# A change to a kernel

A Trainium2 kernel in raw Bass. Each change is traced through the code before it is run; then its result is given, and at the end why.

## The inputs

From the reference program:

~~~python
D_MODEL = 1024
BATCH = 1
SEQ = 512
DEPTH = 2
DEC_BATCH = 8
DEC_SEQ = 4
PAST_LEN = 2048
PAGE_SIZE = 128
N_EVEN = (DEPTH + 1) // 2
N_ODD = DEPTH // 2
CONV_K = 3
EPS = 1e-6
A_WIDTH = D_MODEL // 2
B_HEADS = 8
B_KV_HEADS = 2
B_GROUP = B_HEADS // B_KV_HEADS
B_HEAD_DIM = (D_MODEL // 2) // B_HEADS
WINDOW = 128
AB_SPLITS = [A_WIDTH, 2 * A_WIDTH, 3 * A_WIDTH, 3 * A_WIDTH + B_HEADS * B_HEAD_DIM,
             3 * A_WIDTH + (B_HEADS + B_KV_HEADS) * B_HEAD_DIM]
D_IN_AB = 3 * A_WIDTH + (B_HEADS + 2 * B_KV_HEADS) * B_HEAD_DIM
D_MIX_AB = A_WIDTH + B_HEADS * B_HEAD_DIM
C_HEADS = 8
C_DK = 128
C_DV = D_MODEL // C_HEADS
C_DK_T = C_HEADS * C_DK
C_DV_T = C_HEADS * C_DV
D_IN_C = 2 * C_DK_T + 2 * C_DV_T
HGRN_CHUNK = 64
D_FF = ((8 * D_MODEL // 3 + 255) // 256) * 256
kernel_name = 'hybrid_shortconv_swa_hgrn2_convffn_step'
_drawn_inputs = setup_inputs
def setup_inputs(seed: int = 0) -> dict:
    key = jax.random.key(seed)
    ks = jax.random.split(key, 24)
    f32 = jnp.float32
    def nrm(k, shape, scale=1.0):
        return scale * jax.random.normal(k, shape, f32)
    win_buf = min(WINDOW, PAST_LEN)
    return {
        'x_prompt': nrm(ks[0], (BATCH, SEQ, D_MODEL)),
        'x_sample': nrm(ks[1], (DEC_BATCH, DEC_SEQ, D_MODEL)),
        'state_conv_a': nrm(ks[2], (N_EVEN, DEC_BATCH, CONV_K - 1, A_WIDTH)),
        'cache_swa_k': nrm(ks[3], (N_EVEN, DEC_BATCH, win_buf, B_KV_HEADS, B_HEAD_DIM)),
        'cache_swa_v': nrm(ks[4], (N_EVEN, DEC_BATCH, win_buf, B_KV_HEADS, B_HEAD_DIM)),
        'state_hgrn': nrm(ks[5], (N_ODD, DEC_BATCH, C_HEADS, C_DK, C_DV), 0.3),
        'state_ffn_conv': nrm(ks[6], (DEPTH, DEC_BATCH, CONV_K - 1, D_FF), 0.5),
        'norm_mix_pre': 1.0 + nrm(ks[7], (DEPTH, D_MODEL), 0.02),
        'norm_mix_post': 1.0 + nrm(ks[8], (DEPTH, D_MODEL), 0.02),
        'norm_ffn_pre': 1.0 + nrm(ks[9], (DEPTH, D_MODEL), 0.02),
        'norm_ffn_post': 1.0 + nrm(ks[10], (DEPTH, D_MODEL), 0.02),
        'w_in_ab': nrm(ks[11], (N_EVEN, D_MODEL, D_IN_AB), D_MODEL ** -0.5),
        'conv_a_w': nrm(ks[12], (N_EVEN, CONV_K, A_WIDTH), CONV_K ** -0.5),
        'attn_sinks': nrm(ks[13], (N_EVEN, B_HEADS)),
        'w_out_ab': nrm(ks[14], (N_EVEN, D_MIX_AB, D_MODEL), D_MIX_AB ** -0.5),
        'w_in_c': nrm(ks[15], (N_ODD, D_MODEL, D_IN_C), D_MODEL ** -0.5),
        'hgrn_lb_logits': nrm(ks[16], (DEPTH, C_DK_T)),
        'hgrn_norm_g': 1.0 + nrm(ks[17], (N_ODD, C_DV), 0.02),
        'w_out_c': nrm(ks[18], (N_ODD, C_DV_T, D_MODEL), C_DV_T ** -0.5),
        'w_ffn_up': nrm(ks[19], (DEPTH, D_MODEL, 2 * D_FF), D_MODEL ** -0.5),
        'ffn_conv_w': nrm(ks[20], (DEPTH, CONV_K, D_FF), CONV_K ** -0.5),
        'w_ffn_down': nrm(ks[21], (DEPTH, D_FF, D_MODEL), D_FF ** -0.5),
    }
def setup_inputs(seed=0):
    import zlib
    import numpy as np
    out = dict(_drawn_inputs(seed))
    spreads = {}
    factors = {'norm_ffn_post': 2.914, 'hgrn_norm_g': 5.283}
    for name, (base, spread) in spreads.items():
        noise = np.random.default_rng([zlib.crc32(name.encode()), seed]).standard_normal(out[name].shape)
        drawn = base * np.exp(spread * noise) if base else spread * noise
        out[name] = __import__('jax').numpy.asarray(drawn.astype(out[name].dtype))
    for name, factor in factors.items():
        out[name] = (out[name] * factor).astype(out[name].dtype)
    return out
~~~

## The kernel

This version passes the check below. Parts that the changes do not touch are left out, as marked.

~~~python
from contextlib import ExitStack
import numpy as np
import concourse.bass as bass
from concourse import mybir
F32 = mybir.dt.float32
F32R = mybir.dt.float32r
I32 = mybir.dt.int32
ALU = mybir.AluOpType
ACT = mybir.ActivationFunctionType
AX_X = mybir.AxisListType.X
P = 128
D = 1024
TP, NB, TS = 512, 8, 4
# ... lines 14 to 21 left out
GRP = 4
# ... lines 23 to 26 left out
CH = 128
NCH = TP // CH
# ... lines 29 to 91 left out
def build(nc, dram):
    ctx = ExitStack()
    def sb(name, shape, dt=F32, at=ctx):
        return at.enter_context(nc.sbuf_tensor(name, shape, dt))
    def bank(name):
        return ctx.enter_context(nc.psum_tensor(name, [P, 512], F32))
    def sem(name):
        return ctx.enter_context(nc.semaphore(name))
    with ctx:
# ... lines 101 to 117 left out
        with ExitStack() as at:
            h_hi = sb("h_hi", [P, KD, T], F32R, at)
            h_lo = sb("h_lo", [P, KD, T], F32R, at)
        with ExitStack() as at:
            mix = sb("mix", [P, KD, T], F32, at)
            over = sb("mix_rest", [P, KD, T], F32, at)
            with ExitStack() as a:
# ... lines 125 to 144 left out
                with ExitStack() as b:
# ... lines 146 to 149 left out
                    AT = sb("AT", [P, TP], F32, b)
                    AT_s = sb("AT_s", [NB * TS, NB * TS], F32, b)
                    Sst = sb("Sst", [P, NCH, P], F32, b)
                    vt = sb("vt", [P, NCH, P], F32, b)
                    vt_s = sb("vt_s", [NB * TS, P], F32, b)
                    v_hi_s = sb("v_hi_s", [NB * TS, P], F32R, b)
                    kt = sb("kt", [P, NCH, P], F32, b)
# ... lines 157 to 169 left out
        A = [bank(f"aux{i}") for i in range(4)]
# ... lines 171 to 212 left out
        names = ("fl_ready", "sig_ready", "ff_ready", "lf_ready", "G_ready", "eG_ready", "qG_ready",
                 "kd_diff", "kd_exp", "kd_ready", "lev_diff", "lev_exp", "lev_ready", "diag_diff", "diag_exp",
                 "diag_ready", "al_done", "al_taken", "al_copied", "u_done", "us_done", "st_ready", "oc_done",
# ... lines 216 to 218 left out
        C = {n: sem(n) for n in names}
# ... lines 220 to 267 left out
        def _(pe):
            def half(m, off, out, moving, kt_base, start, stop, tile_waits=None, ks=None, signal=1):
                n, half_, _, kts = half_of(m + off if isinstance(off, int) else m)
                slot = n % 2
                if ks is None or 0 in ks:
                    pe.wait_ge(lo_ready, m + 1 + off)
                for k in ks or range(kts):
                    cols = slice(half_ * HALF + k * P, half_ * HALF + (k + 1) * P)
                    kk_ = kt_base + k
                    if tile_waits is not None:
# ... lines 278 to 309 left out
            def stats(norm):
                for src, ready, count in ((S[2], sq_added, KD - 1), (S[1], sq_ready, KD)):
                    for t in range(2):
                        if src is S[1] and t == 0 and norm % 2:
# ... lines 314 to 316 left out
                        mm = pe.matmul(A[t][:, 0:H], ones[:], src[:, t * H:(t + 1) * H], start=src is S[2],
                                       stop=src is S[1])
                        if src is S[1]:
# ... lines 320 to 393 left out
            pe.wait_ge(set_up, 3)
            keep_warm(12)
            first_pair("in_ab", 0)
            pe.wait_ge(const_in, 48)
            for u in range(2, 18):
                pe.wait_ge(evac, u - 1)
                for e in range(2):
                    m = 2 * u + e
                    half(m, 0, u % 2, h, 4 * e, e == 0, e == 1)
                    for f in extra.get(m, []):
                        f()
            def out_phase(name, moving, norm, ready, first=0):
                for tile in range(first, KD):
                    pe.wait_ge(evac, TILE0[name] + tile - 1)
                    for e in range(2):
                        m = 2 * (UNIT0[name] + tile) + e
                        if tile == KD - 1 and e == 1:
                            last_half(m, moving, 4)
                            continue
                        half(m, 0, tile % 2, moving, 4 * e, e == 0, e == 1, ready if tile == 0 else None)
                stats(norm)
            def yb_ready(k):
                return (yb_lo, 9) if k < GRP else (g_ready, k - GRP + 1)
            out_phase("out_ab", (y_hi, y_lo), 1, yb_ready)
            def ffn(layer):
                name = f"up{layer}"
                norm = 2 + 4 * layer
                def up(i, units):
                    for u in units:
                        pe.wait_ge(evac, TILE0[name] + u - 1 + 4 * i)
                        for e in range(2):
                            half(2 * (UNIT0[name] + u) + e, 8 * i, u % 2, h, 4 * e, e == 0, e == 1)
                first_pair(name, norm)
                up(0, (2, 3))
                with pe.Fori(1, KF // 2) as i:
                    up(i, range(4))
                name = f"down{layer}"
                def down(i, peeled_first):
                    for tile in range(2):
                        pe.wait_ge(evac, TILE0[name] + tile - 1 + 2 * i)
                        for r in range(2):
                            if peeled_first and tile == 0:
                                pe.wait_ge(g_ready, CA + KF * layer + (KFH, KF)[r])
                            for e in range(2):
                                if isinstance(i, int) and i == KD // 2 - 1 and (tile, r, e) == (1, 1, 1):
                                    last_half(2 * (UNIT0[name] + 3) + 1 + 8 * i, (g_hi, g_lo), KFH + 6)
                                    continue
                                half(2 * (UNIT0[name] + 2 * tile + r) + e, 8 * i, tile, (g_hi, g_lo),
                                     KFH * r + 6 * e, r == 0 and e == 0, r == 1 and e == 1)
                down(0, True)
                with pe.Fori(1, KD // 2 - 1) as i:
                    down(i, False)
                down(KD // 2 - 1, False)
                stats(norm + 1)
            ffn(0)
            def levels(hd, which):
                b = (1, 2, 3, 0, 1)[which]
                lhs, rhs = (E2, E1) if which == 0 else (lev[which - 1], lev[which - 1])
                for c in range(NCH):
                    cs = slice(c * CH, (c + 1) * CH)
                    out, moving = A[b][:, cs], rhs[:, cs]
                    rows = CH // 2 if which == 1 else CH
                    if which:
                        out = A[b][0:rows, c * (CH // 2):(c + 1) * (CH // 2)]
                        moving = later(moving, SPANS[which - 1])
                    mm = pe.matmul(out, lhs[:, c * CH:c * CH + rows], moving, start=True, stop=True)
                mm.then_inc(C["al_done"], 1)
            def hgrn_tick(t, prev, cur):
                if prev is not None:
                    if t == 0:
                        pe.wait_ge(C["diag_ready"], 2 * prev + 2)
                        pe.wait_ge(C["v_hi"], prev + 1)
                        levels(prev, 0)
                        pe.wait_ge(C["st_ready"], prev + 1)
                        pe.matmul(A[2][0:NB * TS, 0:NB * TS], E2[:, TP:T], E1[:, TP:T], start=True, stop=True
# ... lines 469 to 475 stand in the diff
                        levels(prev, 3)
# ... lines 477 to 483 stand in the diff
                                      ).then_inc(C["us_done"], 1)
                        pe.wait_ge(C["qG_ready"], prev + 1)
                        pe.wait_ge(state0_in, 16 * prev + 16)
                        for c in range(NCH):
                            cs = slice(c * CH, (c + 1) * CH)
                            mm = pe.matmul(A[3][:, cs], vt[:, c, :], AT[:, cs], start=True, stop=c == 0)
                            if c:
                                mm = pe.matmul(A[3][:, cs], Sst[:, c - 1, :], qG[:, cs], start=False, stop=True)
                        pe.matmul(A[2][:, 0:NB * TS], vt_s[:], AT_s[:], start=True, stop=False,
                                  skip_group_check=True)
                        for b in range(NB):
                            mm = pe.matmul(A[2][:, b * TS:(b + 1) * TS], S0[:, b, :], qG[:, TP + b * TS:TP + (b + 1) * TS],
                                           start=False, stop=True, skip_group_check=True)
                        mm.then_inc(C["oc_done"], 1)
                    if t == 4:
                        pe.wait_ge(C["snew_ready"], 2 * prev + 2)
                        pe.wait_ge(C["osq_ready"], prev + 1)
                        pe.matmul(A[0][:, 0:H], ones[:], S[2][:, 0:H], start=True, stop=True)
                        pe.matmul(A[1][:, 0:H], ones[:], S[2][:, H:T], start=True, stop=True
                                  ).then_inc(C["ostat_done"], 1)
                if cur is not None:
                    if t == (6 if prev is None else 5):
                        pe.wait_ge(C["kd_ready"], cur + 1)
                        if prev is not None:
                            pe.wait_ge(C["ors_ready"], prev + 1)
                        for c in range(NCH):
                            pe.transpose(A[0][:, c * P:(c + 1) * P], kd[:, c * CH:(c + 1) * CH], ident[:])
                        pe.transpose(A[1][0:NB * TS, 0:P], kd[:, TP:T], ident[:]).then_inc(C["kdT_done"], 1)
                    if t == 6:
                        pe.wait_ge(evac, tile("in_c", 2) + 4 * cur)
                        pe.wait_ge(C["kdT_copied"], cur + 1)
                        for c in range(NCH):
                            pe.transpose(A[0][:, c * P:(c + 1) * P], vv[:, c * CH:(c + 1) * CH], ident[:])
                        pe.transpose(A[1][0:NB * TS, 0:P], vv[:, TP:T], ident[:]).then_inc(C["vcT_done"], 1)
                    if t == 7:
                        pe.wait_ge(C["vcT_copied"], cur + 1)
                        if prev is not None:
                            pe.wait_ge(C["og_ready"], prev + 1)
                        for c in range(NCH):
                            mm = pe.matmul(A[2][:, c * P:(c + 1) * P], kt[:, c, :], vt[:, c, :], start=True, stop=True)
                        mm.then_inc(C["u_done"], 1)
            def head(hd, prev, units):
                for u in units:
                    pe.wait_ge(evac, TILE0["in_c"] + u - 1 + 4 * hd)
                    for e in range(2):
                        half(2 * (UNIT0["in_c"] + u) + e, 8 * hd, u % 2, h, 4 * e, e == 0, e == 1)
                        hgrn_tick(2 * u + e, prev, hd)
            first_pair("in_c", 4)
            head(0, None, (2, 3))
            with pe.Fori(1, HEADS) as hd:
                head(hd, hd - 1, range(4))
            def yc_ready(k):
                return (C["oy_lo"], k + 1)
            m = 2 * UNIT0["out_c"]
            for u in range(2):
                pe.wait_ge(evac, TILE0["out_c"] + u - 1)
                for e in range(2):
                    for t in ((0,), (1, 2), (3,), (4,))[2 * u + e]:
                        hgrn_tick(t, HEADS - 1, None)
                    half(m + 2 * u + e, 0, u, (y_hi, y_lo), 4 * e, e == 0, False, yc_ready if u == 0 else None,
                         ks=range(4 - e), signal=int(m + 2 * u + e == m))
            for u in range(2):
                half(m + 2 * u + 1, 0, u, (y_hi, y_lo), 4, False, True, yc_ready if u == 0 else None,
                     ks=[3], signal=1 + u)
            out_phase("out_c", (y_hi, y_lo), 5, None, first=2)
            ffn(1)
        @block.scalar
        def _(act):
            step = Steps(act_step)
            def split(m, off):
                s = m + off if isinstance(off, int) else m
                if s >= 2 * UNITS:
                    return
                n, h_, kt0, kts = half_of(s)
                if h_ == 0:
# ... lines 559 to 562 left out
                act.copy(w_hi[n % 2][:, h_ * HALF:h_ * HALF + kts * P], raw[n % 4][:, cols]).then_inc(hi_ready, 1)
# ... lines 564 to 604 left out
            def probs_copied(s):
                act.wait_ge(pT_done, s + 2)
                if s < 0:
                    act.copy(pT_s[:].rearrange("p a b -> p (a b)"), A[2][:, 0:2 * P]).then_inc(pT_copied, 1)
                    act.copy(pT_n[:].rearrange("p a b -> p (a b)"), A[3][0:TS, 0:2 * P]).then_inc(pT_copied, 1)
# ... lines 610 to 612 left out
                if s < 2:
                    act.copy(pT[:, 1, :], A[3][:]).then_inc(pT_copied, 2)
                    return
                for c in range(2):
                    act.copy(pT[:, c, :], A[2 + c][:]).then_inc(pT_copied, 1)
            def attention_hi(s):
                act.wait_ge(o_done, s + 2)
                if s < 0:
                    for g in range(2):
# ... lines 622 to 624 left out
                        i_ = act.copy(dst, src.rearrange("p b (j t) -> p b j t", j=GRP))
                    i_.then_inc(yb_hi, 1)
# ... lines 627 to 629 left out
                act.copy(y_hi[r, 0:GRP, n * WIN:(n + 1) * WIN], A[2][r, :].rearrange("p (j q) -> p j q", j=GRP)
# ... lines 631 to 637 left out
            def vT(part):
                act.wait_ge(vT_done, part + 1)
                if part == 0:
                    act.copy(vtok[:].rearrange("p a b -> p (a b)"), A[2][:]).then_inc(vT_copied, 1)
                else:
                    b = slice(4 * part - 4, 4 * part)
                    act.copy(vnew[:, b, :].rearrange("p a b -> p (a b)"), A[4 - part][0:TS, :]).then_inc(vT_copied, 1)
            for m in range(1, 36):
# ... lines 646 to 656 left out
                if m >= 12 and r == 5:
                    act.wait_ge(evac, tile("in_ab", 8 + 3 * c))
                    act.copy(y_hi[:, GRP + c, :], S[0][:]).then_inc(g_hi_ready, 1)
# ... lines 660 to 705 left out
            def ffn(layer):
                name = f"up{layer}"
                def up(i, s_off, first=False):
                    for u in range(2):
                        pair = CA + KF * layer + u + 2 * i
                        for t in range(4):
# ... lines 712 to 718 left out
                                else:
                                    act.wait_ge(evac, tile(name, 2 * u) + 4 * i)
                                w = V_CONVF + (layer * 3 + 2) * KF
                                act.activation(S[1][:], S[0][:], ACT.Copy, scale=vec[:, bass.ds(w + u + 2 * i, 1)]
                                               ).then_inc(tap_ready, 1)
                            if t == 2:
                                act.wait_ge(conv_done, pair + 1)
                                act.activation(S[2][:], S[1][:], ACT.Gelu_apprx_tanh).then_inc(act_done, 1)
                            if t == 3:
                                if first and u == 0:
                                    act.wait_ge(rescaled, RESCALED[name] + 2)
                                else:
                                    act.wait_ge(evac, tile(name, 2 * u + 1) + 4 * i)
                                act.copy(g_hi[:, u + 2 * i, :], S[3][:]).then_inc(g_hi_ready, 1)
                up(0, 0, True)
                act.preload_act_table_set("gelu_apprx_tanh_and_others")
                with act.Fori(1, KF // 2 - 1) as i:
                    up(i, 0)
                up(KF // 2 - 1, 8 * (KF // 2 - 1))
                name = f"down{layer}"
                def down(i, s_off):
                    for e in range(2):
                        last = e == 1 and s_off > 0
                        for t in range(4):
                            if last and t == 3:
                                last_out(3 + 4 * layer)
                            split(2 * UNIT0[name] + 4 * e + t + 4 + s_off, 8 * i if s_off == 0 else 0)
                        if not last:
                            out_tile(tile(name, e) + 2 * i, 3 + 4 * layer, 2 * i + e, e)
                with act.Fori(0, KD // 2 - 1) as i:
                    down(i, 0)
                act.preload_act_table_set("natural_log_exp_and_others")
                down(KD // 2 - 1, 8 * (KD // 2 - 1))
                if layer == 0:
                    boundary(3, MIX_PRE, 1, "in_c")
                else:
                    boundary(7)
            ffn(0)
            act.wait_ge(C["lb_ready"], 1)
            act.activation(lb[:, 1:3, :], lb[:, 1:3, :], ACT.Exp).then_inc(C["lb_done"], 1)
            STEPS_C = 7
            def hgrn_tick(t, prev, cur):
                if prev is not None:
                    if t == 0:
                        act.wait_ge(C["gn_ready"], prev + 1)
                        step.mark(act.activation(sg[:], sg[:], ACT.Exp, scale=-1.0))
                        step.wait(act)
                        step.mark(act.activation(sg[:], sg[:], ACT.Ln, bias=1.0))
                        step.wait(act)
                        act.activation(sg[:], sg[:], ACT.Exp, scale=-1.0).then_inc(C["sg_ready"], 1)
                    if t == 3:
                        act.wait_ge(C["oc_done"], prev + 1)
                        act.activation(S[2][:, 0:TP], A[3][:], ACT.Square)
                        act.activation(S[2][:, TP:T], A[2][:, 0:NB * TS], ACT.Square).then_inc(C["osq_ready"], 1)
                        if cur is not None:
                            act.wait_ge(C["s0_scaled"], prev + 1)
                            act.dma_start(S0[:], dram["state0"][cur, :, :, :]).then_inc(state0_in, 16)
                    if t == 4:
                        act.wait_ge(C["ostat_done"], prev + 1)
                        for z in range(2):
                            step.mark(act.activation(S[3][:, z * H:(z + 1) * H], A[z][:, 0:H], ACT.Ln, bias=eps[:],
                                                       scale=1.0 / P))
                        step.wait(act)
                        act.activation(S[3][:], S[3][:], ACT.Exp, scale=-0.5).then_inc(C["ors_ready"], 1)
                        act.wait_ge(C["snew_ready"], 2 * prev + 2)
                        act.dma_start(dram["o_ss"][prev, :, :, :], Snew[:]).then_inc(state_out, 16)
                        act.dma_start(dram["o_sp"][prev, :, :], Sst[:, NCH - 1, :]).then_inc(state_out, 16)
                if cur is not None:
                    if t == 1:
                        act.wait_ge(C["fl_ready"], cur + 1)
                        step.mark(act.activation(S[0][:], S[0][:], ACT.Exp, scale=-1.0))
                        step.wait(act)
                        step.mark(act.activation(S[1][:], S[0][:], ACT.Ln, bias=1.0))
                        step.wait(act)
                        act.activation(S[1][:], S[1][:], ACT.Exp, scale=-1.0).then_inc(C["sig_ready"], 1)
                if prev is not None and t == 1:
# ... lines 795 to 810 stand in the diff
                        act.wait_ge(C["kd_diff"], cur + 1)
                        act.activation(kd[:], kd[:], ACT.Exp).then_inc(C["kd_exp"], 1)
                    if t == 5:
                        act.wait_ge(C["kdT_done"], cur + 1)
                        act.copy(kt[:].rearrange("p a b -> p (a b)"), A[0][:])
                        act.copy(kt_s[R1, :], A[1][R0, 0:P])
                        act.copy(kt_s[R0, :], A[1][R0, 0:P]).then_inc(C["kdT_hi"], 1)
                if prev is not None and t == 5:
                    act.wait_ge(C["oy_ready"], prev + 1)
                    act.copy(y_hi[:, prev, :], S[3][:]).then_inc(C["oy_hi"], 1)
                if cur is not None:
                    if 4 <= t <= 7:
                        l = t - 4
                        act.wait_ge(C["lev_diff"], 4 * cur + l + 1)
                        v = lev[l][:].rearrange("p (n a s) -> p n a s", a=2, s=SPANS[l])
                        act.activation(v[:, :, 0, :], v[:, :, 0, :], ACT.Exp, scale=-1.0)
                        act.activation(v[:, :, 1, :], v[:, :, 1, :], ACT.Exp).then_inc(C["lev_exp"], 1)
                    if t == 7:
                        act.wait_ge(state0_in, 16 * cur + 16)
                        act.wait_ge(C["eG_ready"], cur + 1)
                        if prev is not None:
                            act.wait_ge(state_out, 32 * prev + 32)
                        for b in range(NB):
                            last = TP + (b + 1) * TS - 1
                            i_ = act.activation(Snew[:, b, :], S0[:, b, :], ACT.Copy, scale=eG[:, last:last + 1])
                        i_.then_inc(C["s0_scaled"], 1)
                    if t == 6:
                        act.wait_ge(C["diag_diff"], cur + 1)
                        act.activation(E1[:], E2[:], ACT.Exp)
                        act.activation(E2[:], E2[:], ACT.Exp, scale=-1.0).then_inc(C["diag_exp"], 1)
                        act.wait_ge(C["vcT_done"], cur + 1)
                        act.copy(vt[:].rearrange("p a b -> p (a b)"), A[0][:])
                        act.copy(vt_s[:], A[1][R0, 0:P]).then_inc(C["vcT_copied"], 1)
                        step.mark(act.copy(v_hi_s[:], A[1][R0, 0:P]))
                        step.wait(act)
                        act.copy(v3_s[R2, :], v_hi_s[:])
                        act.copy(v3_s[R0, :], v_hi_s[:]).then_inc(C["v_hi"], 1)
            def head(hd, prev, s_off):
                for t in range(8):
                    for q in halves_at(t, prev is None):
                        split(2 * UNIT0["in_c"] + q + s_off, 8 * hd if s_off == 0 else 0)
                    if isinstance(hd, int) and hd == 0 and t == 1:
                        norm_root(4, rstd)
                    hgrn_tick(t, prev, hd)
            head(0, None, 0)
            base = step.n
            with act.Fori(1, HEADS - 1) as hd:
                step.n = base + STEPS_C * (hd - 1)
                head(hd, hd - 1, 0)
            step.n = base + STEPS_C * (HEADS - 2)
            head(HEADS - 1, HEADS - 2, 8 * (HEADS - 1))
            assert step.n == base + STEPS_C * (HEADS - 1), step.n - base
            for t in range(6):
                hgrn_tick(t, HEADS - 1, None)
            out_phase("out_c", 5)
            boundary(5, FFN_PRE, 1, "up1")
            act.wait_ge(state_out, 32 * HEADS)
            ffn(1)
        @block.vector
        def _(dve):
            step = Steps(dve_step)
            def split(m, off):
                s = m + off if isinstance(off, int) else m
                if s >= 2 * UNITS:
                    return
                n, h_, kt0, kts = half_of(s)
                dve.wait_ge(hi_ready, m + 1 + off)
                cols, to = slice(kt0 * P, (kt0 + kts) * P), slice(h_ * HALF, h_ * HALF + kts * P)
                dve.tensor_tensor(w_lo[n % 2][:, to], raw[n % 4][:, cols], w_hi[n % 2][:, to], ALU.subtract
                                  ).then_inc(lo_ready, 1)
            def col(c, k):
                return vec[:, c + k:c + k + 1] if isinstance(k, int) else vec[:, bass.ds(k + c, 1)]
            def h_lo_tile(pre, k, c):
                dve.wait_ge(h_hi_ready, KD * pre + 1 + k)
                dve.scalar_tensor_tensor(h_lo[:, k, :], x[:, k, :], col(c, k), h_hi[:, k, :], ALU.mult, ALU.subtract
                                         ).then_inc(h_ready, 1)
# ... lines 887 to 965 left out
            def attention_lo(s):
                dve.wait_ge(yb_hi, s + 2)
                if s < 0:
                    for g in range(2):
# ... lines 970 to 973 left out
                        i_ = dve.tensor_tensor(lo, src, hi, ALU.subtract)
                    i_.then_inc(yb_lo, 1)
# ... lines 976 to 1083 left out
                                first_unit(t)
                                continue
                            for q in halves_at(t, first and u == 0):
                                split(2 * UNIT0[name] + 4 * u + q + s_off, 8 * i if s_off == 0 else 0)
                            if t == 1:
                                dve.wait_ge(half_done, 2 * UNIT0[name] + 4 * u + 2 + 8 * i)
                                dve.wait_ge(sp_ready, pair)
                                dve.tensor_tensor(tok2(S[0][:]), acc_v[0], tok2(rstd[:]), ALU.mult).then_inc(evac, 1)
                            if t == 2:
                                conv(S[0], col(w, j), col(w + KF, j), pair, pair)
                            if t == 3:
                                dve.wait_ge(half_done, 2 * UNIT0[name] + 4 * u + 4 + 8 * i)
                                dve.wait_ge(gate_ready, pair + CA + 1)
                                dve.tensor_tensor(tok2(S[3][:]), acc_v[1], tok2(S[2][:]), ALU.mult).then_inc(evac, 1)
                                dve.wait_ge(g_hi_ready, pair + 1)
                                dve.tensor_tensor(g_lo[:, j, :], S[3][:], g_hi[:, j, :], ALU.subtract
                                                  ).then_inc(g_ready, 1)
                base = step.n
                up(0, 0, True)
                per = step.n - base
                base = step.n
                with dve.Fori(1, KF // 2 - 1) as i:
                    step.n = base + per * (i - 1)
                    up(i, 0)
                step.n = base + per * (KF // 2 - 2)
                up(KF // 2 - 1, 8 * (KF // 2 - 1))
                name = f"down{layer}"
                def down(i, s_off):
                    for e in range(2):
                        for t in range(4):
                            if t == 3 and e == 1 and s_off > 0:
                                last_out(2 * UNIT0[name] + 8 + s_off, 2 + 2 * layer)
                            elif t == 3:
                                out_tile(2 * UNIT0[name] + 4 * e + 4 + 8 * i, e, 2 * i + e)
                            split(2 * UNIT0[name] + 4 * e + t + 4 + s_off, 8 * i if s_off == 0 else 0)
                with dve.Fori(0, KD // 2 - 1) as i:
                    down(i, 0)
                down(KD // 2 - 1, 8 * (KD // 2 - 1))
                if layer == 0:
                    boundary(3, 0, MIX_PRE, 1, "in_c")
                else:
                    boundary(7, 1)
            ffn(0)
            def level_ops(l, cur):
                v = lev[l][:].rearrange("p (n s) -> p n s", s=2 * SPANS[l])
                g = G[:, 0:TP].rearrange("p (n s) -> p n s", s=2 * SPANS[l])
                mid = g[:, :, SPANS[l] - 1:SPANS[l]].broadcast_to([P, TP // (2 * SPANS[l]), 2 * SPANS[l]])
                dve.tensor_tensor(v, g, mid, ALU.subtract).then_inc(C["lev_diff"], 1)
            def level_q(l, cur):
                dve.wait_ge(C["lev_exp"], 4 * cur + l + 1)
                v, q = [z.rearrange("p (n a s) -> p n a s", a=2, s=SPANS[l]) for z in (lev[l][:], qn[:, 0:TP])]
                dve.tensor_tensor(v[:, :, 1, :], v[:, :, 1, :], q[:, :, 1, :], ALU.mult).then_inc(C["lev_ready"], 1)
            def states(prev, cur):
                dve.wait_ge(C["u_done"], cur + 1)
                if prev is not None:
                    dve.wait_ge(state_out, 32 * prev + 32)
                step.mark(dve.tensor_copy(Sst[:, 0, :], A[2][:, 0:P]))
                for c in range(1, NCH):
                    step.wait(dve)
                    i_ = dve.scalar_tensor_tensor(Sst[:, c, :], Sst[:, c - 1, :],
                                                  eG[:, (c + 1) * CH - 1:(c + 1) * CH],
                                                  A[2][:, c * P:(c + 1) * P], ALU.mult, ALU.add)
                    if c < NCH - 1:
                        step.mark(i_)
                i_.then_inc(C["st_ready"], 1)
            def kd_and_level0(cur):
                dve.wait_ge(C["G_ready"], cur + 1)
                gp, gs_ = G[:, 0:TP].rearrange("p (c s) -> p c s", c=NCH), sample(G[:, TP:T])
                dve.tensor_tensor(kd[:, 0:TP].rearrange("p (c s) -> p c s", c=NCH),
                                  gp[:, :, CH - 1:CH].broadcast_to([P, NCH, CH]), gp, ALU.subtract)
                dve.tensor_tensor(sample(kd[:, TP:T]), gs_[:, :, TS - 1:TS].broadcast_to([P, NB, TS]), gs_,
                                  ALU.subtract).then_inc(C["kd_diff"], 1)
                level_ops(0, cur)
            def kdT_lo(cur):
                dve.wait_ge(C["kdT_hi"], cur + 1)
                dve.tensor_tensor(kt_s[R2, :], A[1][R0, 0:P], kt_s[R0, :], ALU.subtract).then_inc(C["kdT_copied"], 1)
# ... lines 1160 to 1171 stand in the diff
                    mask = masks[:, 0:1, :].broadcast_to([P, NCH, CH])
                else:
                    span = SPANS[which - 1]
                    n = CH // (2 * span)
                    at = later(AT[:], span).rearrange("p (c n) s -> p c n s", c=NCH)
                    al = A[b][:, 0:TP // 2].rearrange("p (c n s) -> p c n s", c=NCH, s=span)
                    mask = later(masks[:, which, :], span).rearrange("p (c n) s -> p c n s", c=1)
                    mask = mask.broadcast_to([P, NCH, n, span])
                dve.copy_predicated(at, mask, al).then_inc(C["al_taken"], 1)
            def head_out(t, cur):
                u = t // 2
                out = (S[0], qn, vv, gn)[u]
                if isinstance(cur, int) and cur == 0 and t == 1:
                    dve.wait_ge(sq_added, (KD - 1) * 5)
                    first_pair("in_c", (S[0][:], qn[:]))
                    dve.wait_ge(rstd_ready, 10)
                    dve.tensor_tensor(S[0][:], S[0][:], rstd[:], ALU.mult).then_inc(rescaled, 1)
                    dve.wait_ge(rescaled, RESCALED["in_c"] + 1)
                else:
                    dve.wait_ge(half_done, 2 * UNIT0["in_c"] + t + 1 + 8 * cur)
                    dve.tensor_tensor(tok2(out[:]), acc_v[u % 2], tok2(rstd[:]), ALU.mult).then_inc(evac, 1)
                if t == 1:
                    dve.wait_ge(evac, tile("in_c", 0) + 4 * cur)
                    dve.tensor_scalar(S[0][:], S[0][:], -80.0, None, ALU.max).then_inc(C["fl_ready"], 1)
                    if isinstance(cur, int) and cur == 0:
                        dve.tensor_tensor(qn[:], qn[:], rstd[:], ALU.mult).then_inc(rescaled, 1)
                        dve.wait_ge(rescaled, RESCALED["in_c"] + 2)
                if t == 7:
                    dve.wait_ge(evac, tile("in_c", 3) + 4 * cur)
                    dve.tensor_scalar(sg[:], gn[:], -80.0, None, ALU.max).then_inc(C["gn_ready"], 1)
            def hgrn_tick(t, prev, cur):
                if prev is not None:
                    if t == 0:
                        take_level(prev, 0)
                        dve.wait_ge(C["al_done"], 6 * prev + 2)
# ... lines 1207 to 1213 stand in the diff
                        dve.tensor_tensor(vbd[:], v3, own[:], ALU.mult).then_inc(C["vbd_ready"], 1)
                    if t == 4:
                        dve.wait_ge(C["osq_ready"], prev + 1)
                        dve.wait_ge(C["gs_ready"], prev + 1)
                        dve.scalar_tensor_tensor(sg[:, 0:TP], A[3][:], vec[:, V_NG:V_NG + 1], sg[:, 0:TP],
                                                 ALU.mult, ALU.mult)
                        dve.scalar_tensor_tensor(sg[:, TP:T], A[2][:, 0:NB * TS], vec[:, V_NG:V_NG + 1],
                                                 sg[:, TP:T], ALU.mult, ALU.mult).then_inc(C["og_ready"], 1)
                    if t == 5:
                        dve.wait_ge(C["ors_ready"], prev + 1)
                        dve.wait_ge(C["og_ready"], prev + 1)
                        dve.tensor_tensor(S[3][:], S[3][:], sg[:], ALU.mult).then_inc(C["oy_ready"], 1)
                        if cur is not None:
                            level_ops(2, cur)
                            kdT_lo(cur)
                        dve.wait_ge(C["oy_hi"], prev + 1)
                        dve.tensor_tensor(y_lo[:, prev, :], S[3][:], y_hi[:, prev, :], ALU.subtract
                                          ).then_inc(C["oy_lo"], 1)
                if prev is not None and t == 3:
                    if cur is not None:
                        kd_and_level0(cur)
                    dve.wait_ge(C["s0_scaled"], prev + 1)
                    for z in range(2):
                        dve.wait_ge(C["us_done"], 2 * prev + 1 + z)
                        half_b = slice(4 * z, 4 * z + 4)
                        dve.tensor_tensor(Snew[:, half_b, :], Snew[:, half_b, :],
                                          A[z][:].rearrange("p (a b) -> p a b", a=4), ALU.add).then_inc(C["snew_ready"], 1)
                if cur is None:
                    return
                if t == 2:
                    dve.wait_ge(C["sig_ready"], cur + 1)
                    one_lb = lb[:, 7, cur:cur + 1] if isinstance(cur, int) else lb[:, 7, bass.ds(cur, 1)]
                    low = lb[:, 6, cur:cur + 1] if isinstance(cur, int) else lb[:, 6, bass.ds(cur, 1)]
                    dve.scalar_tensor_tensor(kk[:], S[0][:], one_lb, S[1][:], ALU.mult, ALU.mult)
                    step.mark(dve.tensor_scalar(S[1][:], S[1][:], one_lb, low, ALU.mult, ALU.add))
                    step.wait(dve)
                    dve.tensor_scalar(S[1][:], S[1][:], F_FLOOR, None, ALU.max).then_inc(C["ff_ready"], 1)
                    dve.wait_ge(C["lf_ready"], cur + 1)
                    dve.tensor_tensor_scan(G[:], keep[:], S[1][:], 0.0, ALU.mult, ALU.add).then_inc(C["G_ready"], 1)
                if prev is None and t == 3:
                    kd_and_level0(cur)
                if t == 4:
                    level_ops(1, cur)
                    level_q(0, cur)
                if t == 5:
                    if prev is None:
                        level_ops(2, cur)
                    if prev is None:
                        kdT_lo(cur)
                    gp, gs_ = G[:, 0:TP].rearrange("p (c s) -> p c s", s=8), sample(G[:, TP:T])
                    dve.tensor_tensor(E2[:, 0:TP].rearrange("p (c s) -> p c s", s=8), gp,
                                      gp[:, :, 3:4].broadcast_to([P, TP // 8, 8]), ALU.subtract)
                    dve.tensor_tensor(sample(E2[:, TP:T]), gs_, gs_[:, :, 1:2].broadcast_to([P, NB, TS]),
                                      ALU.subtract).then_inc(C["diag_diff"], 1)
                    level_q(1, cur)
                if t == 6:
                    level_ops(3, cur)
                    level_q(2, cur)
                    dve.wait_ge(C["v_hi"], cur + 1)
                    dve.tensor_tensor(v3_s[R1, :], vt_s[:], v_hi_s[:], ALU.subtract).then_inc(C["v_lo"], 1)
                    dve.wait_ge(C["diag_exp"], cur + 1)
                    dve.tensor_tensor(E2[:], E2[:], kk[:], ALU.mult).then_inc(C["diag_ready"], 1)
                if t == 7:
                    level_q(3, cur)
            def head(hd, prev, s_off):
                for t in range(8):
                    first = prev is None and t < 4
                    if t % 2 and not (first and t == 3):
                        head_out(t, hd)
                    if t == 7:
                        states(prev, hd)
                    for q in halves_at(t, prev is None):
                        if not (first and t == 1):
                            split(2 * UNIT0["in_c"] + q + s_off, 8 * hd if s_off == 0 else 0)
                    hgrn_tick(t, prev, hd)
# ... lines 1289 to 1306 left out
        def _(pool):
# ... lines 1308 to 1411 left out
            def hgrn(prev, cur):
                if prev is not None:
                    pool.wait_ge(C["sg_ready"], prev + 1)
                    pool.tensor_tensor(sg[:], sg[:], gn[:], ALU.mult).then_inc(C["gs_ready"], 1)
                if cur is not None:
                    pool.wait_ge(C["kd_exp"], cur + 1)
                    pool.tensor_tensor(kd[:], kd[:], kk[:], ALU.mult).then_inc(C["kd_ready"], 1)
                if cur is not None:
                    for l in range(3):
                        key_level(l, cur)
                        if l == 0:
                            if prev is not None:
                                pool.wait_ge(C["oc_done"], prev + 1)
                            pool.wait_ge(C["eG_ready"], cur + 1)
                            if prev is None:
# ... lines 1427 to 1437 left out
            pool.memset(AT[:], 0.0).then_inc(set_up, 1)
# ... lines 1439 to 1517 left out
~~~

## The check

Each version is built for the chip and then run in the instruction-level simulator with its race detector on. The run must end, and the outputs must be finite and agree with the reference within bounds. A version can fail by a data race, a semaphore race, a deadlock, NaN or inf, wrong values, a read of memory that it has not written, or a refusal by the build. The simulator fills memory that was never written with NaN and refuses most reads of bytes that still belong to an earlier tile.

## Change 1, to the kernel above

~~~diff
--- before.py
+++ after.py
@@ -469,7 +469,7 @@
                                   ).then_inc(C["al_done"], 1)
                     if t == 1:
                         pe.wait_ge(C["lev_ready"], 8 * prev + 8)
-                        pe.wait_ge(C["al_taken"], 4 * prev + 2)
+                        pe.wait_ge(C["al_taken"], 3 * prev + 2)
                         levels(prev, 1)
                         levels(prev, 2)
                     if t == 2:
@@ -477,7 +477,7 @@
                         levels(prev, 4)
                     if t == 3:
                         pe.wait_ge(C["al_copied"], prev + 1)
-                        pe.wait_ge(C["al_taken"], 4 * prev + 4)
+                        pe.wait_ge(C["al_taken"], 3 * prev + 3)
                         pe.wait_ge(C["vbd_ready"], prev + 1)
                         for z in range(2):
                             pe.matmul(A[z][:, :], kt_s[:], vbd[:, 4 * z:4 * z + 4, :], start=True, stop=True
@@ -795,16 +795,24 @@
                     at = AT[:].rearrange("p (c t) -> p c t", c=NCH)
                     wide_, narrow = A[2][0:64, 0:TP // 2], A[3][:, 0:TP // 2]
                     narrow = narrow.rearrange("p (c n s) -> p c n s", c=NCH, n=2)
-                    act.wait_ge(C["al_taken"], 4 * prev + 2)
+                    act.wait_ge(C["al_taken"], 3 * prev + 2)
                     act.wait_ge(C["al_done"], 6 * prev + 3)
                     act.copy(at[0:64, :, 64:128], wide_.rearrange("p (c s) -> p c s", c=NCH))
                     act.wait_ge(C["al_done"], 6 * prev + 4)
                     act.copy(at[0:32, :, 32:64], narrow[0:32, :, 0, :])
-                    act.copy(at[64:96, :, 96:128], narrow[64:96, :, 1, :]).then_inc(C["al_copied"], 1)
+                    act.copy(at[64:96, :, 96:128], narrow[64:96, :, 1, :])
                 if cur is not None:
                     if t == 2:
                         act.wait_ge(C["ff_ready"], cur + 1)
                         act.activation(S[1][:], S[1][:], ACT.Ln).then_inc(C["lf_ready"], 1)
+                if prev is not None and t == 2:
+                    at = AT[:].rearrange("p (c t) -> p c t", c=NCH)
+                    al = A[0][:, 0:TP // 2].rearrange("p (c n s) -> p c n s", c=NCH, n=4)
+                    act.wait_ge(C["al_done"], 6 * prev + 5)
+                    for n in range(4):
+                        i_ = act.copy(at[32 * n:32 * n + 16, :, 32 * n + 16:32 * n + 32], al[32 * n:32 * n + 16, :, n, :])
+                    i_.then_inc(C["al_copied"], 1)
+                if cur is not None:
                     if t == 3:
                         act.wait_ge(C["G_ready"], cur + 1)
                         act.activation(eG[:], G[:], ACT.Exp).then_inc(C["eG_ready"], 1)
@@ -1160,12 +1168,12 @@
             def came(b, which):
                 dve.tensor_copy(arrival[0:NB * TS, which:which + 1], A[b][0:NB * TS, 0:1])
             def take_level(prev, which):
-                b = (1, None, None, 0, 1)[which]
-                order = (0, None, None, 2, 3)[which]
+                b = (1, None, None, None, 1)[which]
+                order = (0, None, None, None, 2)[which]
                 dve.wait_ge(C["al_done"], 6 * prev + which + 1 + (which > 0))
                 if order:
                     dve.wait_ge(C["al_copied"], prev + 1)
-                    dve.wait_ge(C["al_taken"], 4 * prev + order)
+                    dve.wait_ge(C["al_taken"], 3 * prev + order)
                 came(b, which)
                 if which == 0:
                     at, al = [z[:].rearrange("p (c t) -> p c t", c=NCH) for z in (AT, A[b])]
@@ -1207,7 +1215,6 @@
                         came(2, 5)
                         dve.copy_predicated(AT_s[:], mask_s[:], A[2][0:NB * TS, 0:NB * TS]).then_inc(C["al_taken"], 1)
                     if t == 2:
-                        take_level(prev, 3)
                         take_level(prev, 4)
                         dve.wait_ge(C["v_lo"], prev + 1)
                         v3 = v3_s[:].rearrange("p (a b) -> p a b", a=1).broadcast_to([3 * NB * TS, NB, P])
~~~

### Trace

1. Hunks in order.
 - PE t == 1: the `al_taken` wait goes from `4 * prev + 2` to `3 * prev + 2`.
 - PE t == 3: the `al_taken` wait goes from `4 * prev + 4` to `3 * prev + 3`.
 - ACT t == 1: `al_taken` becomes `3 * prev + 2`. The `al_copied` increment leaves the last copy of level 2.
 - ACT t == 2: new code after the `Ln` that signals `lf_ready`. It waits for `al_done` at `6 * prev + 5`, makes four copies from bank A[0] into AT, and increments `al_copied` on the last one.
 - DVE `take_level`: level 3 is dropped from both tuples. Level 4 gets order 2 and waits for `al_taken` at `3 * prev + order`.
 - DVE t == 2: the call `take_level(prev, 3)` is removed.

2. Count of `al_taken`. Per head DVE increments it in `take_level(prev, 0)`, in the AT_s `copy_predicated`, and in `take_level(prev, 4)`, which is three. For prev = 0 the waits are 2 at PE t == 1 and ACT t == 1, 2 in level 4, and 3 at PE t == 3. For prev = 1 they are 5, 5, 5 and 6; for prev = 7 they are 23, 23, 23 and 24. Each equals the number of takes due by then, so the new base of three is consistent in the printed lines.

3. Count of `al_done`. PE gives level 0, the AT_s product, then levels 1, 2, 3 and 4, so six per head. Level 3 is the fifth, and ACT waits for `6 * prev + 5`. Level 4 in `take_level` waits for `6 * prev + 4 + 1 + 1`, the sixth. Both name the right producer.

4. Does the level 3 copy move the right elements? `levels` with which = 3 puts `later(moving, SPANS[2])` into `A[0][0:128, c * 64:(c + 1) * 64]`. The SPANS definition is not printed, but the split into n = 4 fits span 16: 64 columns per chunk as four runs of 16. For n = 0 the copy takes rows 0 to 15 into columns 16 to 31; for n = 3 it takes rows 96 to 111 into columns 112 to 127. Sizes on both sides are [16, 4, 16]. This is the earlier-key by later-query block of each group of 32, in the pattern of the level 1 and level 2 copies.

5. Are the operands legal? Source rows start at partitions 0, 32, 64 and 96 in PSUM, and the destinations start at the same partitions in SBUF. Both are fp32. The Trainium skill's PSUM page gives ScalarE read access to PSUM, so this engine may read A[0].

6. Bank conflict on A[0]? At t == 2 PE writes level 3 into A[0] and then level 4 into A[1]. ACT reads A[0] only after the fifth `al_done`, carried by the last level 3 matmul. The next PE write of A[0] is the `us_done` matmul at t == 3, behind `al_copied >= prev + 1`, whose increment sits on the last of the four copies. The bank is ordered on both sides.

7. Removed increment of `al_copied`. Its printed waiters are PE t == 3 and `take_level` with a non-zero order. Both now wait for the copies at ACT t == 2 instead of those at ACT t == 1. That moves the producer later in ACT's stream, so the instructions now in front of it matter.

8. What does ACT execute before the new producer? At t == 2 with `cur` not None, the order is: `act.wait_ge(C["ff_ready"], cur + 1)`, the `Ln`, then the block `if prev is not None and t == 2` with the wait for `al_done`, the four copies and `al_copied`. ACT's queue is strict FIFO per the Trainium skill's ScalarE and PSUM pages, and a semaphore wait there holds all that follows. So `al_copied` for prev cannot rise before `ff_ready` reaches cur + 1.

9. Who raises `ff_ready`? DVE does, in `hgrn_tick`, in the `cur` part at t == 2: after `sig_ready`, the `kk` product and the `tensor_scalar` into S[1], the next `tensor_scalar` with `F_FLOOR` ends with `.then_inc(C["ff_ready"], 1)`. No other printed line increments it, and all `ff_ready` waits count one per head.

10. What does DVE execute before that? In the same call the `prev` part comes first. Its t == 2 branch is `take_level(prev, 4)`, and since order = 2 it runs `dve.wait_ge(C["al_copied"], prev + 1)`. The `cur` part follows `if cur is None: return`, further down.

11. First trip by hand. Head 0 has prev None, so neither block for prev runs, and DVE gives `ff_ready` = 1 at its t == 2. Then `act.Fori(1, HEADS - 1)` starts with hd = 1, prev = 0, cur = 1. At t == 0 DVE takes level 0 and AT_s, so `al_taken` = 2. At t == 1 ACT copies levels 1 and 2 without any increment, so `al_copied` = 0. At t == 2 ACT waits for `ff_ready >= 2` while its value is 1. DVE at t == 2 waits for `al_copied >= 1` while its value is 0.

12. Can anything break that cycle? DVE raises `ff_ready` to 2 only after its `al_copied` wait. ACT raises `al_copied` to 1 only after its `ff_ready` wait. PE may finish levels 3 and 4 and reach `al_done` = 6, then it stops at t == 3 on `al_copied >= 1`. Pool's printed `hgrn` code increments neither semaphore. In the version before, `al_copied` came at ACT t == 1, ahead of the `ff_ready` wait, so this cycle did not exist.

13. Does another fault come first? Up to hd = 1, t == 2, the altered waits have the same values as before, because prev = 0 makes `3 * prev + 2` and `4 * prev + 2` both 2. No new access to memory runs before the block. Nothing in the changed lines fails earlier.

14. Weighing. The data mapping, the counts and the bank ordering hold. The placement of the copies behind `ff_ready` closes a two-engine cycle between ACT and DVE, met on every schedule at the first trip of the head loop. The forecast is a deadlock.

Verdict before the run: it deadlocks (chance of passing: 3 in 100).

### Result

The version deadlocked.

~~~text
DeadlockException: Deadlock detected!
simulate(): machine quiescent with 7 timeline(s) still parked — deadlock:
  Core 0: DVE waits for ACT, ACT waits for DVE.
  The program has branches, so an instruction said to be still to come may never run.
  Core 0: DVE is stuck at I-9496 (FusedRegOps, just before kernel.py:1169): al_copied (Sem180) is 0 and must be >= 1. ACT I-6673 (TensorCopy, kernel.py:813) would add 1, but comes 5 instructions after I-6666, where ACT is stuck; 2 more instructions would add to it.
  Core 0: ACT is stuck at I-6666 (Activation, kernel.py:807): ff_ready (Sem164) is 1 and must be >= 2. DVE I-8289 (TensorScalarPtr, kernel.py:1257) would add 1, but comes 10 instructions after I-9496, where DVE is stuck; 1 more instruction would add to it.
  Core 0: SP is stuck at I-9410 (FusedRegOps, just before kernel.py:240): lo_ready (Sem105) is 187 and must be >= 188. DVE I-8221 (TensorTensor, kernel.py:887) adds 1 on each pass of its loop, and DVE is stuck in that loop at I-9496; 67 more instructions would add to it.
  Core 0: PL is stuck at I-9205 (TensorTensor, kernel.py:1425): kd_exp (Sem170) is 1 and must be >= 2. ACT I-6690 (Activation, kernel.py:820) would add 1, but comes 13 instructions after I-6666, where ACT is stuck; 1 more instruction would add to it.
  Core 0: PE is stuck at I-3841 (RegisterAlu, just before kernel.py:483): al_copied (Sem180) is 0 and must be >= 1. ACT I-6673 (TensorCopy, kernel.py:813) would add 1, but comes 5 instructions after I-6666, where ACT is stuck; 2 more instructions would add to it.
~~~

## Trying a fix

Steps 8 to 12 hold. DVE's `al_copied` 0 against 1 is the wait in `take_level(prev, 4)`; ACT's `ff_ready` 1 against 2 is the wait before `Ln`. PE, PL and SP follow. The level 3 copies must come before that `ff_ready` wait.

~~~diff
--- before.py
+++ after.py
@@ -802,8 +802,4 @@
                     act.copy(at[0:32, :, 32:64], narrow[0:32, :, 0, :])
                     act.copy(at[64:96, :, 96:128], narrow[64:96, :, 1, :])
-                if cur is not None:
-                    if t == 2:
-                        act.wait_ge(C["ff_ready"], cur + 1)
-                        act.activation(S[1][:], S[1][:], ACT.Ln).then_inc(C["lf_ready"], 1)
                 if prev is not None and t == 2:
                     at = AT[:].rearrange("p (c t) -> p c t", c=NCH)
@@ -814,4 +810,7 @@
                     i_.then_inc(C["al_copied"], 1)
                 if cur is not None:
+                    if t == 2:
+                        act.wait_ge(C["ff_ready"], cur + 1)
+                        act.activation(S[1][:], S[1][:], ACT.Ln).then_inc(C["lf_ready"], 1)
                     if t == 3:
                         act.wait_ge(C["G_ready"], cur + 1)
~~~

ACT now needs only the fifth `al_done` before it raises `al_copied`. PE reaches that at t == 2 without `ff_ready`, so DVE can take level 4 and raise `ff_ready` for `Ln`. The counts stay three takes, six products and one copy signal per head. The copies write blocks of AT disjoint from levels 1 and 2. The remaining risk is a left-out use of `al_copied` or a fault hidden behind the deadlock; both look small. Chance of passing: 91 in 100.

The patched version passed the check.

The run confirms that the cycle is gone and that counts and values hold in the simulator; the patched version was not run on a chip. The patch cures the fault and keeps the whole change. In DVE's stream `ff_ready` already followed `take_level(prev, 4)`, which waits for `al_copied`, so `Ln` has to come after the copies in any case. "must come before that `ff_ready` wait" is too strong: moving DVE's `cur` part ahead of `take_level(prev, 4)` looks able to break the cycle too, but was not run.

## Why change 1 failed

The rule, from the code and the message: an engine's stream stops at a wait, so an increment placed behind it cannot be reached until that wait is met. Here the increment that would meet it stood behind a wait for the blocked one. Before the change, `al_copied` rose at ACT t == 1, ahead of the `ff_ready` wait, and that kept the two engines out of a cycle. The Trainium skill on debugging hangs names unsatisfiable semaphore waits as a cause of hangs, so a chip would hang too (not run).

The trace in hindsight. The forecast of a deadlock was right, and steps 8 to 12 decided it. One citation in step 8 is wrong: the strict FIFO order of ACT's queue is stated on the PSUM page, not on the ScalarE page. The argument does not change.

Step 4 rested on the left-out SPANS definition, inferring span 16. The patched version keeps the same four copies, so the simulator accepts that mapping. It likewise accepts the counts of steps 2 and 3 and the bank order of step 6. Step 12 rested on the printed Pool lines only; the message confirms that the increments awaited come from ACT and DVE.

To carry over. When a semaphore increment moves to a later place in an engine's stream, list every wait it now stands behind. Check whether the engine that satisfies each of them first waits for the moved increment, directly or through other engines.
